# A change to a kernel

A Trainium2 kernel in raw Bass. Each change is traced through the code before it is run; then its result is given, and at the end why.

## The inputs

From the reference program:

~~~python
D_MODEL = 1024
BATCH = 1
SEQ = 1024
DEPTH = 2
PLE_DIM = 256
RET_HEADS = 4
RET_HEAD_DIM = 128
SB_HEADS = 4
SB_HEAD_DIM = 128
RET_WIDTH = RET_HEADS * RET_HEAD_DIM
SB_WIDTH = SB_HEADS * SB_HEAD_DIM
EVEN_WIDTH = RET_WIDTH + SB_WIDTH
EVEN_PROJ = 4 * RET_WIDTH + 4 * SB_WIDTH
RET_CHUNK = 128
SB_BLOCK = 128
ROPE_BASE = 10000.0
RWKV_HEAD_DIM = 64
RWKV_HEADS = D_MODEL // RWKV_HEAD_DIM
DECAY_LORA = 64
ICLR_LORA = 64
VRES_LORA = 32
N_EVEN = (DEPTH + 1) // 2
N_ODD = DEPTH // 2
N_VRES = max(N_ODD - 1, 0)
RMS_EPS = 1e-6
GN_EPS = 1e-5
LNX_EPS = 64e-5
N_MIXERS = 2
ATT_HEADS = 16
ATT_HEAD_DIM = 64
ATT_WIDTH = ATT_HEADS * ATT_HEAD_DIM
QUERY_BLOCK = 128
REC_HEADS = 8
REC_KEY_DIM = 128
REC_VAL_DIM = 128
REC_WIDTH = REC_HEADS * REC_KEY_DIM
REC_VWIDTH = REC_HEADS * REC_VAL_DIM
CHUNK = 64
N_ATT_LAYERS = (DEPTH + 1) // 2
N_REC_LAYERS = DEPTH // 2
EPS = 1e-6
_drawn_inputs = setup_inputs
def setup_inputs(seed=0):
    out = dict(first_inputs(seed))
    for name, value in second_inputs(seed + 1).items():
        if name != "x":
            out[name + "_2"] = value
    return out
def setup_inputs(seed=0):
    import zlib
    import numpy as np
    out = dict(_drawn_inputs(seed))
    spreads = {}
    factors = {'rwkv_w1': 8.0, 'rwkv_w2': 8.0, 'rwkv_lnx_bias': 3.798}
    for name, (base, spread) in spreads.items():
        noise = np.random.default_rng([zlib.crc32(name.encode()), seed]).standard_normal(out[name].shape)
        drawn = base * np.exp(spread * noise) if base else spread * noise
        out[name] = __import__('jax').numpy.asarray(drawn.astype(out[name].dtype))
    for name, factor in factors.items():
        out[name] = (out[name] * factor).astype(out[name].dtype)
    return out
~~~

## The kernel

This version passes the check below. Parts that the changes do not touch are left out, as marked.

~~~python
from contextlib import ExitStack
import numpy as np
import concourse.bass as bass
from concourse import mybir
P = 128
S = 1024
D = 1024
NS = S // P
NK = D // P
F32 = mybir.dt.float32
R32 = mybir.dt.float32r
I32 = mybir.dt.int32
# ... lines 13 to 21 left out
def shape_constants():
# ... lines 23 to 34 left out
    after = (c[None, :] > c[:, None]).astype(np.float64)
# ... lines 36 to 41 left out
    levels.append(np.eye(P))
# ... lines 43 to 46 left out
    parts = {
        "ident": f(np.eye(P)), "cos": f(cos), "sin": f(sin), "intra": f(intra), "kdec": f(kdec), "qrow": f(np.broadcast_to(qdec.T.reshape(1, -1), (P, 512))),
# ... lines 49 to 52 left out
    where, at = {}, 0
# ... lines 54 to 61 left out
    def up(self, *key):
        self.n += self.step
        self.value[key] = self.n
        return self.sem, self.step
    def at(self, *key):
        return self.sem, 1 if Flag.counting else self.base + self.value[key]
# ... lines 68 to 70 left out
    def then_inc(self, sem, step):
        return self
    def wait_ge(self, sem, value):
        return self
# ... lines 75 to 87 left out
class Ctx:
    def __init__(self, nc, ctx, consts, where, scratch):
        self.nc, self.ctx, self.consts, self.where, self.scratch = nc, ctx, consts, where, scratch
        sem = lambda n: ctx.enter_context(nc.semaphore(n))
        self.sems = {kind: [sem(f"{kind}{i}") for i in range(n)]
                     for kind, n in (("pe", 18), ("ve", 26), ("ac", 18), ("po", 12), ("dma", 60))}
# ... lines 94 to 107 left out
    def with_x(self):
        self.xstack = ExitStack()
        self.XH, self.XL = (self.xstack.enter_context(self.nc.sbuf_tensor(f"{n}_{self.nph}", [P, NK, S], R32)) for n in ("XH", "XL"))
# ... lines 111 to 126 left out
    def flag(self, kind):
        sem = self.sems[kind][self.used[kind]]
        self.used[kind] += 1
        self.flags.append(Flag(sem, 16 if kind == "dma" else 1))
        return self.flags[-1]
# ... lines 132 to 134 left out
    def each(self, kind, n):
        return [self.flag(kind) for _ in range(n)]
# ... lines 137 to 150 left out
    def sb(self, name, shape, dt=F32):
        return self.stack.enter_context(self.nc.sbuf_tensor(f"{name}_{self.nph}", shape, dt))
    def right(self, name, shape, dt=F32):
        return self.rstack.enter_context(self.nc.sbuf_tensor(f"{name}_{self.nph}", shape, dt, side="right"))
# ... lines 155 to 164 left out
    for flag, key in marks:
# ... lines 166 to 168 left out
def last_axis(ap, shape):
    return ap.unsqueeze(len(ap.shape)).to_broadcast(shape)
# ... lines 171 to 189 left out
    def at(self, t, part=0):
        return self.got[t % 3].at(t, part)
class Weights:
    def __init__(self, c, srcs, tile, last, slots=2, ahead=3, early=False, side=None):
        self.c, self.srcs, self.tile, self.last, self.ahead = c, srcs, tile, last, ahead
        self.at = [c.raws.take(self, 4, 4 * i) for i in range(2 if side is not None else len(srcs))]
# ... lines 196 to 220 left out
    def ac_part(self, e, i, j):
        raw, wh, _ = self.part(i, j)
# ... lines 223 to 263 left out
        mode = self.blocks[i][0]
# ... lines 265 to 298 left out
class LayerEnd:
    def __init__(self, c, w_out, p, ple_w, gate_w, h, out, next_gain, post_gain=None, mid_gain=None, mixed=None):
# ... lines 301 to 313 left out
        self.pgin, self.mgin, self.ngin = (c.flag("dma") for _ in range(3))
        self.turned, self.ple = c.flag("pe"), c.flag("pe")
        self.squared, self.rooted, self.high, self.sided, self.gate, self.plehigh = (c.flag("ac") for _ in range(6))
        self.kept, self.added, self.scaled, self.summed, self.inverse, self.low, self.gated, self.final, self.normed = (
            c.flag("ve") for _ in range(9))
        self.sidelow, self.plelow = c.flag("ve"), c.flag("ve")
        halves = [(s, half) for half in range(2) for s in range(NS)]
        rows = [(s, half) for s in range(NS) for half in range(2)]
        self.mm = Turns(range(6), [("w", *r) for r in halves] + [(x, *r) for r in halves for x in "gp"])
        self.tb = Turns((6, 7), [("p", *r) for r in rows[:4]] + [("h", *r) for r in rows] + [("n", *r) for r in rows])
# ... lines 324 to 373 left out
    def ve_side(self, e, q):
        for k in range(2):
            cols = slice(512 * q, 512 * (q + 1))
            e.wait_ge(*self.sided.at(q, k))
            e.tensor_tensor(self.pTl[:, k, cols], self.c.banks[self.tb["p", q, k]][:, :], f32(self.pTh[:, k, cols]),
# ... lines 379 to 389 left out
    def sp(self, e, before, following=None):
# ... lines 391 to 400 left out
        if self.pg is not None:
            e.dma_start(self.pg[:, :], row_of(self.post_gain).to_broadcast([P, D])).then_inc(*self.pgin.up())
# ... lines 403 to 411 left out
        if self.next_gain is not None:
            if self.pg is not None:
                e.wait_ge(*self.added.at(NS - 2, 1))
            e.dma_start(self.ng[:, :], row_of(self.next_gain).to_broadcast([P, D])).then_inc(*self.ngin.up())
        if self.mg is not None:
            e.dma_start(self.mg[:, :], row_of(self.mid_gain).to_broadcast([P, D])).then_inc(*self.mgin.up())
# ... lines 418 to 435 left out
    def pe_turn(self, e, kind, s, rows):
        for half in range(2):
            wait_all(e, self.tb_free(self.tb.former[kind, s, half]))
            bank = self.c.banks[self.tb[kind, s, half]]
            for j in range(4):
                k = 4 * half + j
                done = e.transpose(bank[:, j * P:(j + 1) * P], rows[:, k * P:(k + 1) * P], self.c.ident[:, :])
# ... lines 443 to 469 left out
    def pe(self, e, before, marks, following=None):
# ... lines 471 to 533 left out
    def ve_rms(self, e, kind, s):
        st = self.sts[kind, s]
        if kind == "post":
            e.wait_ge(*self.squared.at(kind, s, 1))
            e.tensor_tensor(st[:, 0:1], self.s0[:, s:s + 1], st[:, 1:2], ALU.add).then_inc(*self.summed.up("two", kind, s))
# ... lines 539 to 541 left out
        e.tensor_scalar(st[:, 2:3], st[:, 0:1], 1.0 / D, RMS_EPS, ALU.mult, ALU.add).then_inc(*self.summed.up(kind, s))
        e.wait_ge(*self.rooted.at(kind, s))
        e.reciprocal(st[:, 2:3], st[:, 2:3]).then_inc(*self.inverse.up(kind, s))
        e.wait_ge(*self.inverse.at(kind, s))
# ... lines 546 to 551 left out
    def ac(self, e, before, following=None):
# ... lines 553 to 594 left out
    def ve_post(self, e, s):
# ... lines 596 to 604 left out
        e.tensor_tensor(self.H[:, s, :], self.H[:, s, :], self.residual(s)[:, :], ALU.add).then_inc(*self.added.up(s, 1))
    def ve_add(self, e, s, half):
# ... lines 607 to 609 left out
        e.tensor_tensor(hs, self.c.banks[self.mm["w", s, half]][:, :], hs, ALU.add).then_inc(*self.added.up(s, half))
    def ve_gate(self, e, s, half):
# ... lines 612 to 616 left out
        e.tensor_tensor(self.H[:, s, cs], self.H[:, s, cs], g[:, :], ALU.add).then_inc(*self.final.up("sum", s, half))
    def ve(self, e, before, following=None):
# ... lines 619 to 668 left out
    def po(self, e, before):
# ... lines 670 to 702 left out
class EvenIn:
    GROUPS = ((0, 1), (1, 3), (3, 5), (5, 8))
    def __init__(self, c, x, gain, w_in, z, zt, ret_gain, features):
# ... lines 706 to 709 left out
        self.rows = [c.right(f"h{s}", [P, D]) for s in range(NS)]
# ... lines 711 to 714 left out
        self.meant, self.inverse, self.normed, self.low = (c.flag("ve") for _ in range(4))
# ... lines 716 to 750 left out
    def sp(self, e, before, following):
        c = self.c
        e.dma_start(c.ident[:, :], c.const_in("ident")).then_inc(*c.ident_in.up())
        for s in range(NS):
            e.dma_start(self.rows[s][:, :], self.x[s * P:(s + 1) * P, :]).then_inc(*self.row[s].up())
            if s == 0:
                e.dma_start(self.g[:, :], row_of(self.gain).to_broadcast([P, D])).then_inc(*self.gained.up())
# ... lines 758 to 762 left out
        for what, n, *rest in [x for x in self.order if x[0] == "tile" or "ret" in x]:
            if what == "tile":
# ... lines 765 to 775 left out
                if n == 12:
                    self.ret.sp_tables(e, [(self.turned, (NS - 1, 1)), (self.inverse, (5,))])
# ... lines 778 to 816 left out
    def ac(self, e, before):
        c = self.c
        for what, n, *rest in self.order:
            if "ret" in rest:
                self.ret.ac(e, what, n)
            elif what == "sq":
                for s in range(n, rest[0]):
# ... lines 824 to 826 left out
                    e.activation(self.sq[:, :], self.rows[s][:, :], ACT.Square, accum_out=self.st[:, s:s + 1]) \
# ... lines 828 to 843 left out
    def ve(self, e, before):
        c = self.c
        for what, n, *rest in self.order:
            if "ret" in rest:
                self.ret.ve(e, what, n)
            elif what == "sq":
                st = self.st[:, n:rest[0]]
                e.wait_ge(*self.squared.at(rest[0] - 1))
                e.tensor_scalar(st, st, 1.0 / D, RMS_EPS, ALU.mult, ALU.add).then_inc(*self.meant.up(n))
                e.wait_ge(*self.rooted.at(n))
                e.reciprocal(st, st).then_inc(*self.inverse.up(n))
                e.wait_ge(*self.inverse.at(n))
# ... lines 856 to 867 left out
    def ve_scale(self, e, s):
# ... lines 869 to 872 left out
        e.scalar_tensor_tensor(out=self.tmp[s % 2][:, :], in0=self.rows[s][:, :], scalar=self.st[:, s:s + 1],
# ... lines 874 to 880 left out
    def po(self, e, before):
        for n in range(NS):
            self.ret.po(e, n)
class Retention:
    def __init__(self, c, product, z, zt, gn_gain):
# ... lines 886 to 898 left out
        self.turned, self.scored, self.kv, self.summed, self.yturned = (c.flag("pe") for _ in range(5))
        self.qk, self.ocopied, self.rooted, self.yput = (c.flag("ac") for _ in range(4))
        self.rotated, self.decayed, self.qdec, self.masked, self.stated, self.norm, self.gated = (c.flag("ve") for _ in range(7))
        self.sines, self.gains = c.flag("po"), c.flag("po")
# ... lines 903 to 906 left out
    def sp_tables(self, e, before):
# ... lines 908 to 910 left out
        e.dma_start(self.gn[:, :], row_of(self.gn_gain).to_broadcast([P, 512])).then_inc(*self.tables.up())
# ... lines 912 to 991 left out
    def po(self, e, n):
# ... lines 993 to 997 left out
        sin = self.sin[:, :].rearrange("p (n j) -> p n j", j=64)[:, n, :].unsqueeze(1).to_broadcast([P, 8, 64])
# ... lines 999 to 1019 left out
    def ve_rotate(self, e, n):
        qk = self.zr[n % 2][:, 0:1024].rearrange("p (h a j) -> p h a j", h=8, a=2)
        A, B = (t[:, :].rearrange("p (h a j) -> p h a j", h=8, a=2) for t in (self.A, self.B))
        cos = self.cos[:, :].rearrange("p (n j) -> p n j", j=64)[:, n, :].unsqueeze(1).to_broadcast([P, 8, 64])
# ... lines 1024 to 1033 left out
        e.tensor_tensor(A[:, :, 1, :], A[:, :, 1, :], B[:, :, 1, :], ALU.add).then_inc(*self.rotated.up(n))
# ... lines 1035 to 1040 left out
    def ve_state(self, e, n):
# ... lines 1042 to 1047 left out
        for h in range(4):
            kv = self.c.banks[6][:, h * P:(h + 1) * P]
            if n:
                done = e.scalar_tensor_tensor(out=self.state[:, h, :], in0=self.state[:, h, :], scalar=self.cd[h], in1=kv,
                                              op0=ALU.mult, op1=ALU.add)
# ... lines 1053 to 1055 left out
    def ve_norm(self, e, n):
# ... lines 1057 to 1068 left out
        e.tensor_scalar(self.mv[:, :, 1], self.mv[:, :, 1], GN_EPS, None, ALU.add).then_inc(*self.norm.up("var", n))
        e.wait_ge(*self.rooted.at(n))
        e.reciprocal(self.mv[:, :, 1], self.mv[:, :, 1]).then_inc(*self.norm.up("inverse", n))
        e.wait_ge(*self.norm.at("inverse", n))
# ... lines 1073 to 1084 left out
        for what, lag in (("begin", 0), ("sum", 2), ("weigh", 3)):
# ... lines 1086 to 1092 left out
class Stick:
    def __init__(self, c, even_in, z, zt):
# ... lines 1095 to 1097 left out
        self.ntri, self.nones, self.after = (c.right(n, [P, P]) for n in ("ntri", "nones", "after"))
# ... lines 1099 to 1103 left out
        self.zed, self.sums, self.weighted = (c.flag("pe") for _ in range(3))
        self.soft, self.logged, self.expd, self.high = (c.flag("ac") for _ in range(4))
        self.scaled, self.plus, self.maskw, self.mixed, self.low = (c.flag("ve") for _ in range(5))
        self.keptin, self.keph, self.kepl = c.each("dma", 4), c.flag("ve"), c.flag("ve")
        self.run = c.flag("po")
# ... lines 1109 to 1153 left out
        for what, h, half, kb in self.order:
# ... lines 1155 to 1178 left out
        for what, h, half, kb in self.order:
# ... lines 1180 to 1199 left out
    def po(self, e, before):
# ... lines 1201 to 1203 left out
        for what, h, half, kb in self.order:
            off, n = self.width(half, kb)
            if what == "sum" and kb:
                e.wait_ge(*self.sums.at(h, half, kb))
                e.wait_ge(*self.run.at(h, half, kb + 1))
                e.tensor_tensor(self.r[h][:, off:512], self.r[h][:, off:512], self.spl[h][:, 0:n], ALU.add) \
# ... lines 1210 to 1213 left out
    def ve(self, e, before):
# ... lines 1215 to 1220 left out
        for what, h, half, kb in self.order:
            off, n = self.width(half, kb)
            s, w = self.spl[h], self.w[h]
            if what == "begin":
# ... lines 1225 to 1229 left out
                done = e.scalar_tensor_tensor(out=s[:, 0:n], in0=c.banks[h][:, 0:n], scalar=0.0, in1=self.l[h][:, 0:n],
                                              op0=ALU.max, op1=ALU.add)
# ... lines 1232 to 1250 left out
class Features:
    def __init__(self, c, i):
        self.c = c
        self.rows, self.vt = c.always("vrows", [104, P]), c.always("vt", [P, 104])
# ... lines 1255 to 1260 left out
    def sp(self, e):
        at = 0
        for a in self.srcs:
            e.dma_start(self.rows[at:at + a.shape[0], :], a).then_inc(*self.rowsin.up(at))
            at += a.shape[0]
    def pe(self, e):
        e.wait_ge(*self.rowsin.at(96))
        e.transpose(self.c.banks[7][:, 0:104], self.rows[:, :], self.c.ident[0:104, 0:104]).then_inc(*self.turned.up())
    def ve(self, e):
# ... lines 1270 to 1272 left out
        for t, n in ((self.omu, "mu"), (self.omka, "k_a")):
            src = self.vt[:, VECS[n]:VECS[n] + t.shape[1]]
            done = e.tensor_scalar(t[:, :], src, -1.0, 1.0, ALU.mult, ALU.add)
# ... lines 1276 to 1278 left out
class OddIn:
    def __init__(self, c, i, zt, lora, features):
# ... lines 1281 to 1293 left out
        self.whole, self.mixed, self.low, self.added = (c.flag("ve") for _ in range(4))
        self.part, self.high, self.inner = (c.flag("ac") for _ in range(3))
        self.smalls, self.slow, self.shigh = (c.early(kind) for kind in ("pe", "ve", "ac"))
        self.sbank = [EARLY, (6, 7)]
        self.zeroed = c.flag("po")
        self.ends = [(self.project.tile, (7, 7)), (self.project.gated, (7, 7)), (self.inner, (1,)), (self.zeroed, ())]
    def cols(self, half):
# ... lines 1301 to 1318 left out
    def ac_shift(self, e, n, half):
        c, ps = self.c, self.cols(half)
# ... lines 1321 to 1333 left out
    def ve_shift(self, e, n, half):
        c, ps = self.c, self.cols(half)
        for k in range(NK):
# ... lines 1337 to 1340 left out
            e.scalar_tensor_tensor(out=self.xs[x][:, :], in0=self.HN[:, k, ps], scalar=self.features.vt[:, 8 * n + k:8 * n + k + 1],
                                   in1=self.us[x][:, :], op0=ALU.mult, op1=ALU.add).then_inc(*self.mixed.up(n, half, k))
# ... lines 1343 to 1355 left out
    def pe_small(self, e, half, m, bank):
        c, ws = self.c, slice(P * m, P * m + P)
        for k in range(NK):
            if half == 0 and m == 0:
                e.wait_ge(*self.slow.at(k))
            xh, xl = c.XH[:, k, self.cols(half)], c.XL[:, k, self.cols(half)]
# ... lines 1362 to 1366 left out
    def ac_first(self, e, x):
# ... lines 1368 to 1370 left out
        for k in range(4 * x, 4 * x + 4):
            for raw, cols, scale in self.scaled(k):
                done = e.activation(self.sh[:, k, cols], raw, ACT.Copy, scale=scale)
            done.then_inc(*self.shigh.up(k))
    def ve_first(self, e, x):
        for k in range(4 * x, 4 * x + 4):
            e.wait_ge(*self.shigh.at(k))
            for raw, cols, scale in self.scaled(k):
                done = e.scalar_tensor_tensor(out=self.sl[:, k, cols], in0=raw, scalar=scale, in1=f32(self.sh[:, k, cols]),
# ... lines 1380 to 1393 left out
    def ac(self, e, before):
# ... lines 1395 to 1397 left out
        for half in range(2):
# ... lines 1399 to 1408 left out
            e.activation(self.lora[0:64, self.cols(half)], self.lora[0:64, self.cols(half)], ACT.Tanh).then_inc(*self.inner.up(half))
# ... lines 1410 to 1420 left out
    def ve(self, e, before):
        c = self.c
        wait_all(e, before)
        for k in range(NK):
            e.tensor_tensor(self.HN[:, k, 1:S + 1], f32(c.XH[:, k, :]), f32(c.XL[:, k, :]), ALU.add) \
# ... lines 1426 to 1429 left out
        for half in range(2):
            e.wait_ge(*self.inner.at("B", half))
            e.wait_ge(*self.smalls.at(0, half))
            e.tensor_tensor(self.lora[:, self.cols(half)], c.banks[self.sbank[half][0]][:, :], self.B[:, 0:512], ALU.add) \
# ... lines 1434 to 1446 left out
    def po(self, e, before):
# ... lines 1448 to 1452 left out
NSUB = 31
DECAY = SQRT_E_INV
PLACED = {
# ... lines 1456 to 1461 left out
    6: ((-1, 'tail', 1, 5), (1, 'bonus'), (1, 'solve', 4)),
    7: ((1, 'solve', 2), (0, 'gates')),
    8: ((2, 'lora', 0), (1, 'solve', 3)),
    9: ((1, 'solve', 4),),
    10: ((2, 'keys'), (1, 'solve', 2)),
    11: ((0, "tail", 0, 0), (2, 'lora', 1), (2, 'scan'), (1, 'solve', 3)),
    12: ((1, 'solve', 4),),
    13: ((0, 'tail', 0, 1), (1, 'solve', 2)),
    14: ((2, 'norm'), (0, 'tail', 0, 2), (1, 'solve', 3)),
    15: ((1, 'solve', 4),),
# ... lines 1472 to 1484 left out
def rwkv_order():
# ... lines 1486 to 1492 left out
    def solve(q, rows):
        for _ in range(rows):
            some(q, ("solve", row.setdefault(q, 0)))
            row[q] += 1
    row[0] = 28
    solve(0, NSUB - 28)
# ... lines 1499 to 1510 left out
    for u, (p, n) in enumerate(steps):
        after = steps[u + 1] if u < 63 else None
        group = groups[u // 2 + 1] if u < 62 else None
        for j, part in enumerate("ruy"):
# ... lines 1515 to 1520 left out
            for q, what, *rest in PLACED[3 * n + j]:
                if what == "solve":
                    solve(p + q, rest[0])
# ... lines 1524 to 1533 left out
def rwkv_beside():
    steps = {t: [(x[0], 0, *x[1:]) if isinstance(x, tuple) else (x, 0) for x in BESIDE.get(t, ())] for t in range(-4, 16)}
    for s in range(28):
        steps[12 + s // 7].append(("solve", 0, s))
    return steps
class Rwkv:
    def __init__(self, c, i, z, zt, lora, features, host):
# ... lines 1541 to 1548 left out
        self.after, self.upto, self.heads2, self.cols2 = (
            c.right(n, [P, c.where[n][1]]) for n in ("after", "upto", "heads2", "cols2"))
# ... lines 1551 to 1561 left out
        self.pn, self.pt, self.ptt = (c.sb(n, [64, 32, 32]) for n in ("pn", "pt", "ptt"))
        self.outer = c.sb("outer", [64, 256])
# ... lines 1564 to 1569 left out
        self.R, self.U, self.S, self.SG = c.sb("R", [P, P]), c.sb("U", [P, P]), c.sbs("S", [P, P], 2), c.sb("SG", [P, P])
# ... lines 1571 to 1573 left out
        self.uses = Turns((6, 7), [k for part in sum((self.first[t] for t in sorted(self.first)), []) + self.order for k in self.banks_used(*part)])
        self.tables, self.wain, self.vin, self.gin, self.kin, self.rin = (
            c.flag("dma"), c.flag("dma"), c.each("dma", 2), c.flag("dma"), c.flag("dma"), c.flag("dma"))
        self.nout, self.npk, self.tout, self.ttout, self.tin, self.ttin, self.stored = (
            *(c.flag("dma") for _ in range(6)), c.each("dma", 2))
        self.lor, self.side, self.alike, self.prod, self.score, self.tturned, self.step, self.yturned = (
            c.flag("pe") for _ in range(8))
        self.sig, self.scaled, self.root, self.exps, self.tokens, self.level, self.rucopy, self.turned, self.tailed = (
# ... lines 1582 to 1588 stand in the diff
    def beside(self, e, t, part):
        for what, p, *rest in self.first[t]:
            part(e, what, p, *rest)
    def shifted(self):
        host = self.host
        return [(host.low, (3, 1, NK - 1)), (host.high, (3, 1, NK - 1)), (host.smalls, (1, 1))]
    def xready(self, k):
        return self.xlow.at(k, 1)
    def row_back(self, k):
        return (self.kk, self.t)[FETCHED.index(k) % 2][:, :]
    def row_free(self, k):
        return {0: [(self.step, ("u", 6, NS - 1))], 1: [], 2: [], 6: [(self.step, ("y", 7, 3))], 4: [(self.prod, ("F", 7, 3))], 5: [],
# ... lines 1601 to 1604 left out
        if what in ("norm", "tokens"):
# ... lines 1606 to 1608 left out
        if what in ("unit", "bonus"):
# ... lines 1610 to 1615 left out
        flag = {"lora": self.sig, "norm": self.root, "unit": self.prep, "bonus": self.bonused, "alike": self.alone,
                "tokens": self.tokens, "tail": self.out}[former[0]]
# ... lines 1618 to 1623 left out
        at = NS * p + n - by
        return (at // NS, at % NS) if at >= 0 else None
    def group_before(self, p, g):
        at = 4 * p + g - 1
# ... lines 1628 to 1631 left out
        at = 64 * p + 16 * q
# ... lines 1633 to 1697 left out
            self.sp_rest(e, p)
    def sp_rest(self, e, p):
        e.dma_start(self.r[:, :], self.zt[p * P:(p + 1) * P, :]).then_inc(*self.rin.up(p))
    def sp_pack(self, e, p, part):
        if part == 0:
            e.wait_ge(*self.alone.at(p, 3, 1))
            for q in range(4):
# ... lines 1705 to 1711 stand in the diff
            e.dma_start(self.pn[:, :, :].rearrange("p a b -> p (a b)"), self.packed(p, 0)).then_inc(*self.npk.up(p))
    def sp_unpack(self, e, p):
        x = p % 2
        flat = lambda t: t[:, :, :].rearrange("p a b -> p (a b)")
        if p < 2:
            e.wait_ge(*self.zeros.at("T", x))
# ... lines 1718 to 1724 stand in the diff
        for n, t, out, done, key in ((1, self.T[x], self.tin, self.tout, ("t", p)), (2, self.TT[x], self.ttin, self.ttout, (p,))):
            e.wait_ge(*done.at(*key))
            for q in range(4):
                e.dma_start(self.diagonal(t, q), self.blocks(p, n, q)).then_inc(*out.up(p, q))
    def pe(self, e, before):
        wait_all(e, before)
        for what, p, *rest in self.order:
# ... lines 1732 to 1810 left out
    def pe_level(self, e, p, g, part):
# ... lines 1812 to 1814 left out
        if part == "X":
            if g == 0:
                e.wait_ge(*self.tin.at(p, 3))
                e.wait_ge(*(self.cleared.at(p) if p else self.zeros.at("T", 1)))
# ... lines 1819 to 1822 left out
        elif part == "G":
# ... lines 1824 to 1830 left out
            done.then_inc(*self.prod.up("G", p, g))
# ... lines 1832 to 1845 left out
        done.then_inc(*self.prod.up(part, p, g))
# ... lines 1847 to 1858 left out
    def pe_chain(self, e, p, n, part):
# ... lines 1860 to 1862 left out
        if part == "r":
            e.wait_ge(*self.masked.at(p, n, 1))
            e.wait_ge(*self.tokens.at(p, n))
            if n in (4, 5):
                for _ in range(2):
# ... lines 1868 to 1903 left out
    def ac_part(self, e, what, p, *rest):
# ... lines 1905 to 1926 left out
        elif what == "level":
            self.ac_level(e, p, *rest)
        elif what == "tokens":
            n, former = rest[0], self.ago(p, rest[0], 2)
            e.wait_ge(*self.tturned.at(p, n))
            if former:
                e.wait_ge(*self.step.at("y", *former))
# ... lines 1934 to 1940 stand in the diff
        elif what == "tail":
            half, part = rest
            if part == 1:
                e.wait_ge(*self.tail.at("free", p, half))
                e.activation(self.sq[:, :], self.yc[:, :], ACT.Square).then_inc(*self.tailed.up("squares", p, half))
            elif part == 3:
                v = self.vars[half][:, :]
# ... lines 1948 to 1951 left out
    def ac_prepare(self, e, what, p, *rest):
# ... lines 1953 to 1971 left out
        elif what == "spread":
            e.wait_ge(*self.prep.at("inverse", p))
# ... lines 1974 to 1987 left out
    def ac_level(self, e, p, g, part):
        b1, b2, x = self.c.banks[3], self.c.banks[2], p % 2
        gs = slice(4 * g, 4 * g + 4)
        four = lambda b, rows, at, n, step, off=0: \
            b[rows, at:at + 4 * step].rearrange("p (a t) -> p a t", a=4)[:, :, off:off + n]
        r = [slice(32 * q, 32 * q + 32) for q in range(4)]
        if part == "X":
            if (p, g) == (0, 0):
                e.wait_ge(*self.zeros.at("X"))
            e.wait_ge(*self.prod.at("X", p, g))
            e.activation(self.X[r[1], :, 0:32], four(b1, r[1], 0, 32, P), ACT.Copy)
            e.activation(self.X[r[3], :, 32:64], four(b1, r[3], 0, 32, P, 64), ACT.Copy).then_inc(*self.level.up("X", p, g))
        elif part == "G":
            e.wait_ge(*self.prod.at("G", p, g))
            e.activation(self.T[x][r[1], gs, 0:32], four(b2, r[1], 0, 32, 32), ACT.Copy).then_inc(*self.level.up("G", p, g))
            e.wait_ge(*self.prod.at("H", p, g))
            e.activation(self.TT[x][r[0], gs, 32:64], four(b1, r[0], 0, 32, 64), ACT.Copy)
            e.activation(self.TT[x][r[2], gs, 96:128], four(b1, r[1], 0, 32, 64, 32), ACT.Copy).then_inc(*self.level.up("H", p, g))
        elif part == "Y":
            e.wait_ge(*self.prod.at("Y", p, g))
            e.activation(self.Y[64:128, :, :], four(b2, slice(64, 128), P, 64, 64), ACT.Copy).then_inc(*self.level.up("Y", p, g))
        else:
            e.wait_ge(*self.prod.at("F", p, g))
# ... lines 2011 to 2026 left out
    def ve_part(self, e, what, p, *rest):
# ... lines 2028 to 2033 left out
        elif what == "alike":
            m = rest[0]
            if m == 0 and p >= 2:
                e.wait_ge(*self.prod.at("Y", p - 2, 3))
            for hh in range(2):
                e.wait_ge(*self.alike.at(p, m, hh))
                two = self.NT[p % 2][:, :, :].rearrange("p (n h) t -> p n h t", h=2)[:, 2 * m:2 * m + 2, hh, :]
                e.tensor_tensor(two, self.bank(what, p, m, hh)[:, 0:2 * P].rearrange("p (a t) -> p a t", a=2),
                                self.nafter[:, :].unsqueeze(1).to_broadcast([P, 2, P]), ALU.mult).then_inc(*self.alone.up(p, m, hh))
        elif what == "scores":
            n, u, former = rest[0], NS * p + rest[0], self.ago(p, rest[0], 2)
            for hh in range(2):
                e.wait_ge(*self.score.at(p, n, hh))
                if hh == 0 and former:
# ... lines 2048 to 2055 stand in the diff
            k = rest[0]
            e.wait_ge(*self.xhigh.at(k, 1))
            e.tensor_tensor(self.c.XL[:, k, :], self.row_back(k), f32(self.c.XH[:, k, :]), ALU.subtract).then_inc(*self.xlow.up(k, 1))
        elif what == "end":
            half = rest[0]
            e.wait_ge(*self.xhigh.at(7, half))
            e.wait_ge(*self.step.at("y", 7, NS - 1))
            e.tensor_tensor(self.c.XL[:, 7, HALVES[half]], self.zo[half][:, :], f32(self.c.XH[:, 7, HALVES[half]]), ALU.subtract) \
# ... lines 2064 to 2071 left out
    def ve_prepare(self, e, what, p):
# ... lines 2073 to 2075 left out
        if what == "scan":
            e.wait_ge(*self.sig.at(p, 1, 1))
            if p == 0:
                e.wait_ge(*self.zeros.at("b"))
            for n in range(NS):
                ns = self.chunk(n)
                done = e.tensor_tensor_scan(b[:, n, 1:P + 1], l[:, ns], l[:, ns], 0.0, ALU.add, ALU.bypass)
            done.then_inc(*self.prep.up("scan", p))
        elif what == "norm":
# ... lines 2085 to 2087 left out
            e.reciprocal(self.nr[:, :], self.nr[:, :]).then_inc(*self.prep.up("inverse", p))
        elif what == "centre":
# ... lines 2090 to 2096 left out
            e.tensor_tensor(G[:, 0:7], G[:, 0:7], mid[:, 1:8], ALU.add)
# ... lines 2098 to 2129 left out
            e.tensor_tensor(AR[:, :, 1, :], three(self.r[:, :]), self.e1[:, :, 1:P + 1], ALU.mult).then_inc(*self.fact.up(what, p))
        elif what == "rkr":
            e.wait_ge(*self.prep.at("k", p))
            e.scalar_tensor_tensor(out=t, in0=self.r[:, :], scalar=self.vec("r_k", p), in1=k, op0=ALU.mult, op1=ALU.mult) \
                .then_inc(*self.fact.up(what, p))
        elif what == "bonus":
            e.wait_ge(*self.vin[p % 2].at(p))
            for h in range(2):
# ... lines 2138 to 2155 stand in the diff
            return
        if part == "u" and n:
            e.wait_ge(*self.state.at(p, n - 1))
            e.tensor_scalar(self.SG[:, :], self.S[u % 2][:, :], G, None, ALU.mult).then_inc(*self.state.up("old", p, n))
        elif part == "y":
            if u == 0:
                e.wait_ge(*self.zeros.at("S"))
# ... lines 2163 to 2167 left out
            for hh in range(2):
                hs, nx = slice(64 * hh, 64 * hh + 64), self.S[(u + 1) % 2]
                s = bank[hs, 2 * P + 64 * hh:2 * P + 64 * hh + 64]
                if n:
                    done = e.scalar_tensor_tensor(out=nx[hs, hs], in0=s, scalar=G[hs, :], in1=self.SG[hs, hs], op0=ALU.mult, op1=ALU.add)
# ... lines 2173 to 2175 left out
    def ve_tail(self, e, p, half, part):
# ... lines 2177 to 2179 left out
        if part == 0:
            e.wait_ge(*self.step.at("y", p, 4 * half + 3))
            e.tensor_reduce(m[:, :], y8(bank), AX, ALU.add, negate=True).then_inc(*self.tail.up("sum", p, half))
# ... lines 2183 to 2185 left out
            e.tensor_tensor(y8(yc), y8(bank), last_axis(m[:, :], each), ALU.add).then_inc(*self.tail.up("free", p, half))
        elif part == 2:
            e.wait_ge(*self.tailed.at("squares", p, half))
            e.tensor_reduce(v[:, :], y8(sq), AX, ALU.add).then_inc(*self.tail.up("squares", p, half))
            e.wait_ge(*self.tail.at("squares", p, half))
            e.tensor_scalar(v[:, :], v[:, :], 1.0 / 64, LNX_EPS, ALU.mult, ALU.add).then_inc(*self.tail.up("var", p, half))
        elif part == 4:
            e.wait_ge(*self.tailed.at("root", p, half))
            e.reciprocal(v[:, :], v[:, :]).then_inc(*self.tail.up("inverse", p, half))
            e.wait_ge(*self.tail.at("inverse", p, half))
            e.tensor_tensor(y8(yc), y8(yc), last_axis(v[:, :], each), ALU.mult).then_inc(*self.tail.up("normed", p, half))
        elif part == 5:
# ... lines 2198 to 2200 left out
            e.scalar_tensor_tensor(out=zo, in0=self.bank("tail", p, half)[:, :], scalar=self.vec("gain", p),
                                   in1=self.bv[p % 2][:, HALVES[half]], op0=ALU.mult, op1=ALU.add).then_inc(*self.out.up("sum", p, half))
# ... lines 2203 to 2205 left out
            e.scalar_tensor_tensor(out=zo, in0=zo, scalar=self.vec("bias", p), in1=self.g[:, HALVES[half]], op0=ALU.add, op1=ALU.mult) \
                .then_inc(*self.out.up(p, half))
    def po(self, e, before):
# ... lines 2209 to 2211 left out
        done.then_inc(*self.zeros.up("S"))
        e.memset(self.X[:, :, :], 0.0).then_inc(*self.zeros.up("X"))
        for x in range(2):
            e.memset(self.T[x][:, :, :], 0.0)
            e.memset(self.TT[x][:, :, :], 0.0).then_inc(*self.zeros.up("T", x))
        for what, p, *rest in self.order:
            self.po_part(e, what, p, *rest)
    def po_part(self, e, what, p, *rest):
# ... lines 2220 to 2225 stand in the diff
                e.wait_ge(*self.turned.at(p - 1))
                e.wait_ge(*(self.cleared.at(p - 1) if p > 1 else self.zeros.at("T", 1)))
            else:
                e.wait_ge(*self.host.project.tile.at(6, 7))
            e.memset(self.pt[:, :, :], 0.0).then_inc(*self.eye.up("zero", p))
            e.wait_ge(*self.eye.at("zero", p))
            e.memset(self.pt[:, :, :].rearrange("p a b -> p (a b)")[:, 0:1024:33], 1.0).then_inc(*self.eye.up(p))
            if p:
                e.wait_ge(*self.eye.at(p))
                if p >= 2:
                    e.wait_ge(*self.prod.at("Y", p - 2, 3))
                e.memset(self.T[p % 2][32:64, :, 0:32], 0.0).then_inc(*self.cleared.up(p))
# ... lines 2238 to 2280 left out
def fox_order():
# ... lines 2282 to 2289 left out
    for name in "fqkvg":
# ... lines 2291 to 2293 left out
        order += {"f": [("sums", 0)], "k": [("load", 0, x) for x in ("rows", "q", "k")],
                  "v": [("vturn", 0, x) for x in range(2)]}.get(name, [])
    done = []
    for n in range(128 + 4):
        at = lambda lag: 0 <= n - lag < 128
# ... lines 2299 to 2302 left out
        done = []
# ... lines 2304 to 2318 left out
        long = {0: ("load", 2 * p - 1, "rows"), 1: ("load", 2 * p - 1, "q"), 2: ("load", 2 * p - 1, "k")}
        if p < 8:
            long |= {8: ("load", 2 * p, "rows"), 9: ("load", 2 * p, "q"), 10: ("load", 2 * p, "k")}
# ... lines 2322 to 2329 left out
class Fox:
    def __init__(self, c, i, zt):
# ... lines 2332 to 2336 left out
        at = {"q": 0, "k": 1024, "v": 2048, "g": 3072}
        self.tile = c.early("pe")
        self.xlow, self.xrest = c.flag("ve"), c.flag("po")
# ... lines 2340 to 2344 left out
        self.v, self.g, self.rest = c.sbs("vv", [P, NS, 4, 64], 2, R32), c.sbs("gg", [P, S], 2), c.sbs("rest", [P, 256], 2)
        self.e = c.sbs("w", [P, S], 2)
        self.WH, self.WL = c.sbs("WH", [P, 8, 256], 2, R32), c.sbs("WL", [P, 8, 256], 2, R32)
        self.st, self.one = c.sbs("st", [P, 6], 4), c.sb("fb", [P, 1])
# ... lines 2349 to 2360 left out
        self.tables, self.fills, self.biasin, self.sumsout = (c.flag("dma") for _ in range(4))
        self.rows, self.stored, self.back = c.each("dma", 2), c.each("dma", 2), len(self.seq)
        self.scored, self.turned, self.vturned, self.weighted = (c.flag("pe") for _ in range(4))
        self.copied, self.high, self.expd, self.whigh, self.vhigh, self.xhigh, self.biased, self.logged, self.lower = (
            c.flag("ac") for _ in range(9))
        self.ready, self.zeroed, self.low, self.most, self.scale, self.wlow, self.vlow, self.gated, self.mixed, self.summed = (
            c.flag("ve") for _ in range(10))
        self.ones = c.flag("po")
# ... lines 2369 to 2372 left out
    def parts(self, n):
        _, half, qb = self.of(n)
# ... lines 2375 to 2398 left out
    def sp(self, e, before, following):
# ... lines 2400 to 2408 left out
        for what, n, *rest in self.order:
# ... lines 2410 to 2415 left out
            elif what == "load" and rest[0] == "rows":
# ... lines 2417 to 2425 left out
    def sp_rows(self, e, h):
        _, at = self.rows_of(h)
# ... lines 2428 to 2433 left out
        for dst, r, j in (("qx", 2, 0), ("qx", 3, 1), ("kx", 0, 2), ("kx", 1, 3)):
            e.dma_start(f32(self.x[h % 2][dst][at + r:at + r + 1, :]), self.zt[2048 + 16 * j + h:2049 + 16 * j + h, :]) \
                .then_inc(*self.rows[h % 2].up(h, j))
# ... lines 2437 to 2476 left out
    def pe_scores(self, e, n):
        h, half, qb = self.of(n)
        x, qs = self.x[h % 2], slice(qb * P, (qb + 1) * P)
        if qb == 0:
            e.wait_ge(*self.low.at(h, "k"))
            e.wait_ge(*self.rows[h % 2].at(h, 3))
# ... lines 2483 to 2510 left out
    def ac(self, e, before):
        c = self.c
        wait_all(e, before)
        for what, n, *rest in self.order:
# ... lines 2515 to 2526 left out
            elif what == "load" and rest[0] != "rows":
                name = rest[0]
                hr, _ = self.rows_of(n)
# ... lines 2530 to 2606 left out
    def ve(self, e, before):
# ... lines 2608 to 2610 left out
        for what, n, *rest in self.order:
            if what == "split" and n > 1:
                self.w.ve(e, n)
            elif what == "tile" and rest[0] == "g":
                g = self.half(self.g[n % 2], rest[1])
                e.wait_ge(*self.copied.at(n, "g", rest[1]))
                e.scalar_tensor_tensor(out=g, in0=g, scalar=1.0, in1=c.banks[self.mms[n, "g", rest[1]]][:, :], op0=ALU.add, op1=ALU.mult) \
# ... lines 2618 to 2625 left out
            elif what == "load" and rest[0] != "rows":
                name = rest[0]
                hr, _ = self.rows_of(n)
# ... lines 2629 to 2665 left out
    def ve_sums(self, e):
# ... lines 2667 to 2673 left out
        e.tensor_tensor_scan(fl, a, a, 0.0, ALU.add, ALU.bypass).then_inc(*step.up("scan"))
# ... lines 2675 to 2691 left out
    def ve_scale(self, e, n):
        half, st = n % 8 // 4, self.st[n % 4]
        e.wait_ge(*self.expd.at(n, half))
        if half:
            e.tensor_tensor(st[:, 3:4], st[:, 3:4], st[:, 4:5], ALU.add).then_inc(*self.scale.up("sum", n))
            e.wait_ge(*self.scale.at("sum", n))
        e.reciprocal(st[:, 5:6], st[:, 3:4]).then_inc(*self.scale.up("inverse", n))
        e.wait_ge(*self.scale.at("inverse", n))
        w = self.e[n % 2][:, 0:P * (n % 8 + 1)]
        e.tensor_scalar(w, w, st[:, 5:6], None, ALU.mult).then_inc(*self.scale.up(n))
    def ve_mixed(self, e, n):
# ... lines 2703 to 2705 left out
        g, rest = self.g[p % 2][hr, qs], self.rest[n // 2 % 2][hr, :]
        e.wait_ge(*self.lower.at(n))
        e.tensor_tensor(rest, self.c.banks[5][hr, 0:256], rest, ALU.add).then_inc(*self.mixed.up("sum", n))
# ... lines 2709 to 2717 left out
    def po(self, e, before):
# ... lines 2719 to 2746 left out
        for at, x, name, half in ((0, h, "q", 0), (1, h, "q", 1), (2, h + 1, "f", 0), (3, h + 1, "f", 1), (5, h, "v", 0),
                                  (6, h, "v", 1), (8, h, "g", 0), (9, h, "g", 1)):
# ... lines 2749 to 2759 left out
class Hgrn:
    def __init__(self, c, w_in, zt, rec_lb, out_gain):
# ... lines 2762 to 2765 left out
        at = {"q": 0, "f": 1024, "v": 2048, "g": 3072}
# ... lines 2767 to 2804 left out
        self.setup_pe, self.score, self.turned, self.kv, self.sum = (c.flag("pe") for _ in range(5))
        self.setup_ac, self.sig, self.log, self.expd, self.put, self.copied, self.ocopy, self.rooted, self.high = (
            c.flag("ac") for _ in range(9))
        self.setup_ve, self.gate, self.scan, self.diff, self.put_ve, self.qd, self.stated, self.norm = (
            c.flag("ve") for _ in range(8))
        self.gated, self.yout, self.k2d, self.kd = (c.flag("ve") for _ in range(4))
        self.cleared = c.flag("po")
        self.marks = [[(self.low, (7, s // 4))] for s in range(NS)]
        self.ends = [(self.low, (7, 1)), (self.cleared, (7,))]
    def cols(self, n):
# ... lines 2815 to 2883 left out
    def pe_products(self, e, h, l):
# ... lines 2885 to 2889 left out
        for half in range(2):
# ... lines 2891 to 2894 left out
            for n in range(4):
                ns = self.cols(4 * half + n)
                done = e.matmul(bank[:, self.cols(n)], b[:, ns], a[:, ns], start=True, stop=True)
            done.then_inc(*self.score.up(h, l, half))
    def pe_turn(self, e, h, kind, half, src):
        wait_all(e, self.mm_free(self.mms.former[h, kind, half]))
        for j in range(4):
            done = e.transpose(self.c.banks[self.mms[h, kind, half]][:, self.cols(j)], src[:, self.cols(4 * half + j)],
                               self.c.ident[:, :])
        done.then_inc(*self.turned.up(h, kind, half))
    def pe_chunk(self, e, h, n):
        x, ns = h % 2, self.cols(n)
# ... lines 2907 to 2919 left out
        done = e.matmul(ob[:, 0:P], self.buf["acc"][x][:, ns], self.buf["v"][x][:, ns], start=True, stop=n == 0)
# ... lines 2921 to 2970 left out
    def ac_part(self, e, h, part):
# ... lines 2972 to 2992 left out
        if 13 <= part < 21:
# ... lines 2994 to 2998 left out
            e.activation(self.o[:, self.cols(n)], ob[:, 0:P], ACT.Copy).then_inc(*self.ocopy.up("o", h, n))
# ... lines 3000 to 3014 left out
    def ac_put(self, e, h, l):
        m = 64 >> l
        if l == 0:
            e.wait_ge(*self.cleared.at(h))
# ... lines 3019 to 3052 left out
    def ve_part(self, e, h, part):
# ... lines 3054 to 3056 left out
        if part == 1:
            e.wait_ge(*self.sig.at("f", h, 1))
            e.tensor_scalar(f[:, :], f[:, :], self.lb[:, 0, h:h + 1], self.lb[:, 1, h:h + 1], ALU.mult, ALU.add) \
                .then_inc(*self.gate.up("f", h))
            e.tensor_scalar(k[:, :], k[:, :], self.lb[:, 0, h:h + 1], None, ALU.mult).then_inc(*self.gate.up("k", h))
        if part == 2:
# ... lines 3063 to 3065 left out
            e.tensor_tensor_scan(bb[:, :], self.reset[:, :], f[:, :], 0.0, ALU.mult, ALU.add).then_inc(*self.scan.up(h))
# ... lines 3067 to 3082 left out
        if part == 11:
            e2 = self.D[self.ds[h, 8]]
            wait_all(e, self.d_free(self.ds.former[h, 8]))
            e.tensor_tensor(split3(e2[:, :]), split3(bb[:, :])[:, :, P - 1:P].to_broadcast([P, NS, P]), split3(bb[:, :]),
# ... lines 3087 to 3098 left out
        if part == 20:
            e.wait_ge(*self.ocopy.at(h, NS - 1))
            e.tensor_scalar(st[:, 1, :], st[:, 1, :], 1.0 / P, RMS_EPS, ALU.mult, ALU.add).then_inc(*self.norm.up("mean", h))
            e.wait_ge(*self.rooted.at(h))
            e.reciprocal(st[:, 1, :], st[:, 1, :]).then_inc(*self.norm.up("inverse", h))
            e.wait_ge(*self.norm.at("inverse", h))
            for n in range(NS):
                ns = self.cols(n)
# ... lines 3107 to 3118 left out
    def ve_bounds(self, e):
        lb, c = self.lb, self.c
        step = self.setup_ve
        two = lambda: lb[:, 2, :].unsqueeze(1).to_broadcast([P, 2, 8])
        e.wait_ge(*self.setup_pe.at())
        e.tensor_copy(lb[:, 0:2, :], c.banks[0][:, 0:16].rearrange("p (l h) -> p l h", l=2)).then_inc(*step.up("rows"))
        e.wait_ge(*step.at("rows"))
# ... lines 3126 to 3129 left out
        e.tensor_tensor(lb[:, 2, :], lb[:, 0, :], lb[:, 1, :], ALU.add).then_inc(*step.up("sum"))
        e.wait_ge(*step.at("sum"))
        e.reciprocal(lb[:, 2, :], lb[:, 2, :]).then_inc(*step.up("inverse"))
        e.wait_ge(*step.at("inverse"))
        e.tensor_tensor(lb[:, 0:2, :], lb[:, 0:2, :], two(), ALU.mult).then_inc(*step.up())
        e.wait_ge(*step.at())
    def ve_decay(self, e, h, l):
        m, d = 64 >> l, self.D[self.ds[h, l]]
        bv, dv = self.halves(self.buf["b"][h % 2], l), self.halves(d, l)
        ref = bv[:, :, 0, m - 1:m].to_broadcast([P, S // (2 * m), m])
# ... lines 3140 to 3142 left out
    def ve_put(self, e, h, l):
        lv = self.levels[:, :].bitcast(I32).rearrange("p (l t) -> p l t", l=8)
        mask = lv[:, l, :].unsqueeze(1).to_broadcast([P, 4, P])
# ... lines 3146 to 3151 left out
    def ve_state(self, e, h, n):
# ... lines 3153 to 3157 left out
        if n:
            e.wait_ge(*self.stated.at(h, n - 1))
            e.scalar_tensor_tensor(out=nx[:, :], in0=self.state[self.states[h, n - 1]][:, :], scalar=self.st[h % 2][:, 0, n:n + 1],
                                   in1=ob[:, P:2 * P], op0=ALU.mult, op1=ALU.add).then_inc(*self.stated.up(h, n))
        else:
            e.tensor_copy(nx[:, :], ob[:, P:2 * P]).then_inc(*self.stated.up(h, n))
    def po(self, e, before):
        wait_all(e, before)
        for what, h, *rest in self.order:
            if what == "part" and rest[0] == 0:
                if h >= 2:
                    e.wait_ge(*self.sum.at(h - 2, NS - 1))
                e.memset(self.buf["acc"][h % 2][:, :], 0.0).then_inc(*self.cleared.up(h))
def program(nc, i, consts, out, where):
# ... lines 3172 to 3177 left out
    with ExitStack() as ctx:
# ... lines 3179 to 3196 left out
        rwkv.following, rwkv.then = end1.w, end1
# ... lines 3198 to 3249 left out
        def gpsimd(e):
            even_in.po(e, [])
            stick.po(e, even_in.freed)
            odd_in.po(e, end0.ends)
            rwkv.po(e, odd_in.ends)
            fox.po(e, end1.ends)
            hgrn.po(e, end2.ends)
        for engine in (sync, tensor, vector, scalar, gpsimd):
# ... lines 3258 to 3289 left out
~~~

## The check

Each version is built for the chip and then run in the instruction-level simulator with its race detector on. The run must end, and the outputs must be finite and agree with the reference within bounds. A version can fail by a data race, a semaphore race, a deadlock, NaN or inf, wrong values, a read of memory that it has not written, or a refusal by the build. The simulator fills memory that was never written with NaN and refuses most reads of bytes that still belong to an earlier tile. The race detector takes semaphore waits and drains, with what follows from them, as order. Queue order serves between TensorE's matmuls and transposes, except in the row-tile case below; on another engine it does not order a compute instruction's write after an earlier compute instruction's read, whatever the distance. It also counts as data races, when nothing orders them, two engines on one PSUM bank and 32-partition quadrant, reads included; two matmuls from different row tiles of one tiling mode into one bank and quadrant; and two Pool instructions in which different Q7 cores both read or both write the same 16 partitions, the cores being counted from each operand's start partition. A wait on an engine's compute instruction covers its earlier compute instructions. Most reads of SBUF or PSUM bytes last written under another tensor's name are refused, padding included.

## Change 1, to the kernel above

~~~diff
--- before.py
+++ after.py
@@ -1582,7 +1582,7 @@
             c.flag("ac") for _ in range(9))
         self.masks, self.prep, self.fact, self.bonused, self.alone, self.solved, self.masked, self.state, self.tail, self.out = (
             c.flag("ve") for _ in range(10))
-        self.zeros, self.eye, self.cleared = (c.flag("po") for _ in range(3))
+        self.zeros, self.eye, self.cleared, self.poolsolved = (c.flag("po") for _ in range(4))
         self.fetched, self.xhigh, self.xlow, self.following = c.each("dma", 2), c.flag("ac"), c.flag("ve"), None
         self.then = None
         self.ends = [(self.xlow, (7, 1))]
@@ -1705,7 +1705,7 @@
                 e.dma_start(self.blocks(p, 0, q), self.diagonal(self.NT[p % 2], q)).then_inc(*self.nout.up(p, q))
         else:
             if p:
-                e.wait_ge(*self.solved.at(p - 1, NSUB - 1))
+                e.wait_ge(*self.inverse(p - 1).at(p - 1, NSUB - 1))
             else:
                 e.wait_ge(*self.host.project.tile.at(6, 7))
             e.wait_ge(*self.nout.at(p, 3))
@@ -1718,7 +1718,7 @@
         else:
             e.wait_ge(*self.prod.at("Y", p - 2, 3))
             e.wait_ge(*self.step.at("u", p - 2, NS - 1))
-        e.wait_ge(*self.solved.at(p, NSUB - 1))
+        e.wait_ge(*self.inverse(p).at(p, NSUB - 1))
         e.dma_start(self.packed(p, 1), flat(self.pt)).then_inc(*self.tout.up("t", p))
         e.wait_ge(*self.turned.at(p))
         e.dma_start(self.packed(p, 2), flat(self.ptt)).then_inc(*self.ttout.up(p))
@@ -1934,7 +1934,7 @@
             e.activation(self.KBV[(NS * p + n) % 2][:, :, :], self.bank("tokens", p, n)[:, 0:3 * P].rearrange("p (a b) -> p a b", a=3),
                          ACT.Copy).then_inc(*self.tokens.up(p, n))
         elif what == "unpack":
-            e.wait_ge(*self.solved.at(p, NSUB - 1))
+            e.wait_ge(*self.inverse(p).at(p, NSUB - 1))
             if p:
                 e.wait_ge(*self.ttout.at(p - 1))
             e.activation(self.ptt[:, :, :], self.pt[:, :, :].rearrange("p a b -> p b a"), ACT.Copy).then_inc(*self.turned.up(p))
@@ -2048,8 +2048,8 @@
                     e.wait_ge(*self.step.at("y", *former))
                 e.tensor_tensor(self.M[u % 2][:, hh, :], self.c.banks[4 + hh][:, 0:3 * P],
                                 self.mask3[:, :, :].rearrange("p a t -> p (a t)"), ALU.mult).then_inc(*self.masked.up(p, n, hh))
-        elif what == "solve":
-            self.ve_solve(e, p, rest[0])
+        elif what == "solve" and p == 0:
+            self.solve(e, p, rest[0], self.solved)
         elif what == "tail":
             self.ve_tail(e, p, *rest)
         elif what == "back":
@@ -2138,18 +2138,20 @@
                 e.wait_ge(*self.side.at("bonus", p, h))
                 e.tensor_tensor(self.bv[p % 2][:, HALVES[h]], self.bank(what, p, h)[:, :], self.v[p % 2][:, HALVES[h]], ALU.mult) \
                     .then_inc(*self.bonused.up(p, h))
-    def ve_solve(self, e, p, s):
+    def inverse(self, p):
+        return self.solved if p == 0 else self.poolsolved
+    def solve(self, e, p, s, done):
         rows, cols = NSUB - s, s + 1
         t, prod = self.pt[:, s + 1:32, 0:cols], self.outer[:, 0:rows * cols].rearrange("p (a b) -> p a b", a=rows)
         if s == 0:
             e.wait_ge(*self.npk.at(p))
             e.wait_ge(*self.eye.at(p))
         else:
-            e.wait_ge(*self.solved.at(p, s - 1))
+            e.wait_ge(*done.at(p, s - 1))
         e.tensor_tensor(prod, last_axis(self.pn[:, s, s + 1:32], [64, rows, cols]),
-                        self.pt[:, s, 0:cols].unsqueeze(1).to_broadcast([64, rows, cols]), ALU.mult).then_inc(*self.solved.up("outer", p, s))
-        e.wait_ge(*self.solved.at("outer", p, s))
-        e.tensor_tensor(t, t, prod, ALU.add).then_inc(*self.solved.up(p, s))
+                        self.pt[:, s, 0:cols].unsqueeze(1).to_broadcast([64, rows, cols]), ALU.mult).then_inc(*done.up("outer", p, s))
+        e.wait_ge(*done.at("outer", p, s))
+        e.tensor_tensor(t, t, prod, ALU.add).then_inc(*done.up(p, s))
     def ve_chain(self, e, p, n, part):
         u, bank, G = NS * p + n, self.c.banks[0], self.G[p % 3][:, n:n + 1]
         if n == NS - 1:
@@ -2220,6 +2222,10 @@
         if what == "begin":
             wait_all(e, self.shifted())
             e.memset(self.b[:, :, 0:1], 0.0).then_inc(*self.zeros.up("b"))
+        if what == "solve" and p:
+            if rest[0] == 0:
+                e.wait_ge(*self.cleared.at(p))
+            self.solve(e, p, rest[0], self.poolsolved)
         if what == "pack" and rest[0] == 0:
             if p:
                 e.wait_ge(*self.tout.at("t", p - 1))
~~~

### Trace

**Step 1. The diff, hunk by hunk.**
- 1582: one more Pool flag, `poolsolved`, is taken from the 12 `po` semaphores.
- 1705: `sp_pack` part 1 waits on `self.inverse(p - 1)` before loading `pn`.
- 1718: `sp_unpack` waits on `self.inverse(p)` before storing `pt`.
- 1934: ACT "unpack" waits on the same before reading `pt` and writing `ptt`.
- 2048: VectorE performs "solve" for p == 0 only.
- 2138: `ve_solve` becomes `solve(e, p, s, done)`, on `pn`, `pt`, `outer`; `inverse(p)` picks the flag.
- 2220: Pool performs "solve" for p of 1 to 7, with a wait on `cleared.at(p)` at s == 0.
- No shape, bank or slot changes.

**Step 2. Flag keys and counts.** For p = 0 there are 31 steps of two increments on `solved`, 62. For p = 1..7, `poolsolved` gets 7 × 62 = 434, below the 496 that `solved` had. Keys `("outer", p, s)` and `(p, s)` are both raised through `done.up`. SP and ACT look up `(p, 30)` through `inverse`, so p = 0 finds `solved` and p = 1 finds `poolsolved`. Printed Pool flags across all classes come to 10 before (Retention 2, Stick 1, OddIn 1, Rwkv 3, Fox 2, Hgrn 1) and 11 after, within 12 even with no reuse. Flags in left-out lines cannot be counted.

**Step 3. Is the instruction legal on Pool?** Both `tensor_tensor` calls use float32 SBUF operands of shape [64, rows, cols]. At s = 0 that is [64, 31, 1], at s = 15 [64, 16, 16] = 256 elements, exactly `outer`'s 256, and at s = 30 [64, 1, 31]. No PSUM operand appears, which matters because the Trainium skill's PSUM page bars GpSimd from PSUM. Stick's `po` already issues a `tensor_tensor` with add, and here the broadcasts are zero steps in at most three dimensions. The `pt` update writes exactly the elements it reads.

**Step 4. Order inside the Pool recurrence.** Could consecutive Pool steps overlap? For p = 1, s = 0: waits on `cleared.at(1)`, `npk.at(1)`, `eye.at(1)`; product into `outer`; wait on `("outer",1,0)`; add into `pt`. At s = 1 the product first waits on `(1, 0)`, which covers the read of `outer` and the write of `pt`. The same holds at s = 15 and s = 30. Every same-engine dependency has a completion wait.

**Step 5. Handover of `outer`, `pn` and `pt` between iterations.** Does Pool at p = 1 overwrite `outer` while VectorE still reads it? Pool waits on `npk.at(1)`; that DMA is issued after `e.wait_ge(*self.inverse(p - 1).at(p - 1, NSUB - 1))`, which is `solved.at(0, 30)`, VectorE's final add. For p = 2 the chain runs through `poolsolved.at(1, 30)`, and for p = 7 through `(6, 30)`. The same wait protects `pn`, since the final add follows the last product. For `pt`, the Pool memset waits on `tout.at("t", p-1)` and `turned.at(p-1)`; ACT raises the latter only after `inverse(p-1)`. Then `eye.at(p)` is waited on by `solve`. All three buffers are ordered.

**Step 6. Q7 cores.** The memset `self.T[p % 2][32:64, :, 0:32]` starts at partition 32, so counted from its start, cores 0 and 1 write 32–63. `solve` starts at 0, and cores 2 and 3 write 32–63. Can these two collide? For p = 1 the first product comes after `e.wait_ge(*self.cleared.at(p))`. In reverse, `T` memset p+1 follows `eye.at(p+1)`, whose `pt` memset waited on `turned.at(p)`, itself after `poolsolved.at(p, 30)`. The `pt` memsets start at 0, on the same cores as `solve`. The new wait is what separates the pair.

**Step 7. Deadlock on Pool's queue.** Pool can now block before issuing `eye` for a later p, or block on `turned(p)` before its own solves. Visible `PLACED` entries for solve of p+1 are 4, 2, 3, 4, 2, 3, 4, 2, 3, 4 at indices 6 to 15, and these total 31. No "pack" or "unpack" lies at 6 to 15, so Pool's `pt` memset for a later p is never between them. If it comes at 16 or later, all 31 solves precede it in the queue; if at 0 to 5, it is in the next round. Solve's own inputs, `npk` and `eye`, were needed by VectorE at this same position, and `cleared.at(p)` is raised in the same pack block as `eye`. Its `prod.at("Y", p - 2, 3)` wait concerns an older p. No printed cycle forms. Placements 0–5 and 16–23 are left out.

**Step 8. VectorE waits that vanish for p ≥ 1.** VectorE no longer waits on `npk.at(p)` and `eye.at(p)`. Did something ride on them? "alike" rewrites `NT[p % 2]`, which the DMAs counted by `nout(p-2)` read. It waits on `prod.at("Y", p - 2, 3)`; PE reached it after `tin.at(p-2, 3)`, those DMAs came after SP's wait for `nout.at(p-2, 3)`. VectorE's scan waits on `zeros.at("b")` and the chain on `zeros.at("S")`, both explicitly. `T` is protected from the Pool clear by PE's wait on `cleared.at(p)` before level X, and ACT's G copy follows that product. VectorE writes in left-out tail and prepare lines cannot be checked.

**Step 9. Dispatch.** With p ≥ 1, "solve" falls past VectorE's branch, as "pack", which has no VectorE branch in print, must already do. A catch-all in lines 2064–2071 is unseen. The early solves in `rwkv_beside` all have p = 0 and stay on VectorE; Pool's `and p` rejects them, so none is done twice or dropped.

**Step 10. End of the phase.** `ends` holds `xlow(7, 1)`, a VectorE flag, and formerly VectorE's queue covered solve 7. Are `pt` and `outer` now released too soon? VectorE's end part waits on `step.at("y", 7, 7)`; PE's chain needs the level products, those need `tin.at(7, 3)`, and SP issued that after `poolsolved.at(7, 30)`. So the last Pool add finishes before the phase's end.

**Step 11. Weighing.** No fault appears in the printed lines. Arithmetic and operands are unchanged, so values should hold. The riskiest new access is Pool's first product of each p beside the partition-32 memset and the previous owner's use of `outer`; `e.wait_ge(*self.cleared.at(p))` and `e.wait_ge(*self.npk.at(p))` close it. Remaining risk is an order in left-out VectorE lines that leaned on the removed waits. The forecast is that the version passes.

Verdict before the run: it passes the check (chance of passing: 87 in 100).

### Result

The version passed the check. It also gave the right result on a Trainium2 chip.

## Why change 1 passed

A near version failed with a data race:

~~~text
RaceCondition: Serialization hazard (Pool instruction with Q7 core 0 writing SBUF partitions 32-47 then Pool instruction with Q7 core 2 writing SBUF partitions 32-47): the earlier instruction is Pool instruction #93 and engine Pool is only synchronized with Pool instructions through #92 when the current instruction issues; two Q7 cores both reading, or both writing, the same 16 SBUF partitions at the same time can corrupt data and hang the Pool engine (seen on trn2 hardware). Make the Pool engine wait for the earlier instruction's completion before it issues the current one.
Earlier instruction:
[cut]
~~~

From that version to this one:

~~~diff
--- before.py
+++ after.py
@@ -2224,4 +2224,6 @@
             e.memset(self.b[:, :, 0:1], 0.0).then_inc(*self.zeros.up("b"))
         if what == "solve" and p:
+            if rest[0] == 0:
+                e.wait_ge(*self.cleared.at(p))
             self.solve(e, p, rest[0], self.poolsolved)
         if what == "pack" and rest[0] == 0:
~~~

The place most easily broken is Pool's own queue at the start of each solve with `p` from 1 to 7. The last Pool write of the "pack" block is `e.memset(self.T[p % 2][32:64, :, 0:32], 0.0)`. Its operand starts at partition 32, so core 0 writes 32-47. The first product into `self.outer` starts at partition 0, so core 2 writes 32-47. Inside `solve`, `e.wait_ge(*self.eye.at(p))` covers Pool's instructions only up to the memset of ones, issued before that clear. The line that keeps it right is `e.wait_ge(*self.cleared.at(p))` at `rest[0] == 0`.

The near version differs only by lacking that wait. Its message names core 0 then core 2 writing 32-47, with Pool synchronized through #92 and the earlier instruction being #93. #93 is likely the clear of `T`, #92 likely the memset of ones, and the current instruction likely the first product for `p == 1`; the message as printed names none of them. The deciding rule, that Pool must wait for the earlier instruction's completion, is the message's. The GPSIMD page agrees that consecutive Pool instructions are no barrier between cores. In the kernel before the change, VectorE did every solve, so this pair of Pool instructions did not exist.

The trace in hindsight. The forecast was right. Step 6 decided it: it found cores 0 and 1 of the clear against cores 2 and 3 of the solve on partitions 32-63, and closed the pair with the wait on `cleared.at(p)`, the pair the near version's run fits. Recounted: 7 × 62 = 434 increments, 16 × 16 = 256 elements of `outer`, solve rows 4+2+3+4+2+3+4+2+3+4 = 31, and 11 printed Pool flags.

Steps 2, 7, 8 and 9 rested partly on left-out lines: unprinted flags, placements outside 6 to 15, VectorE's tail and prepare lines, and a possible catch-all branch. The simulator pass settles those doubts for the checker; the chip run adds a right result on trn2.

To carry over. When work moves onto Pool, compare the start partition of each of its operands with those of the Pool instructions just before it. If different Q7 cores both read or both write the same 16 partitions, look for a wait on the last of those instructions, since a wait on an earlier one does not cover it.
